# A change to a kernel

A Trainium2 kernel in Tile for eight cores. Each change is traced through the code before it is run; then its result is given, and at the end why.

## The inputs

From the reference program:

~~~python
D_MODEL = 1024
BATCH = 1
SEQ = 512
DEPTH = 2
CHUNK = 64
EPS = 1e-6
NEG_INF = -1e30
N_NORMS = 6
D_FF = 2816
FFN_RES = 0.5
ROPE_THETA = 10000.0
C_CONV = D_MODEL // 2
CONV_K = 31
H_DIFF = 4
HD_DIFF = 64
DV_DIFF = 2 * HD_DIFF
W_DIFF = H_DIFF * 2 * HD_DIFF
Q_BLOCK = 128
H_CH = 8
HD_CH = 64
W_CH = H_CH * HD_CH
PAST_CHUNKS = 8
BAND = (PAST_CHUNKS + 1) * CHUNK
REL_PAST_MAX = 256
REL_FUT_MAX = CHUNK - 1
N_REL = REL_PAST_MAX + REL_FUT_MAX + 1
N_BRANCH = 3
OFF_GLU = 0
OFF_DQ = OFF_GLU + 2 * C_CONV
OFF_DK = OFF_DQ + W_DIFF
OFF_DV = OFF_DK + W_DIFF
OFF_CQ = OFF_DV + W_DIFF
OFF_CK = OFF_CQ + W_CH
OFF_CV = OFF_CK + W_CH
OFF_GATE = OFF_CV + W_CH
D_IN = OFF_GATE + N_BRANCH * D_MODEL
kernel_name = "hybrid_gated_conv_diffattn_chunkattn_macaron"
_drawn_inputs = setup_float32
def setup_float32(seed: int = 0) -> dict:
    key = jax.random.key(0)
    ks = jax.random.split(key, 24)
    f32 = jnp.float32
    def w(k, shape, fan_in):
        return jax.random.normal(k, shape, f32) * fan_in ** -0.5
    x = jax.random.normal(ks[0], (BATCH, SEQ, D_MODEL), f32)
    norm_g = 1.0 + 0.05 * jax.random.normal(ks[1], (DEPTH, N_NORMS, D_MODEL), f32)
    ffn1_in = w(ks[2], (DEPTH, D_MODEL, 2 * D_FF), D_MODEL)
    ffn1_out = w(ks[3], (DEPTH, D_FF, D_MODEL), D_FF)
    w_in = w(ks[4], (DEPTH, D_MODEL, D_IN), D_MODEL)
    gate_b = 0.1 * jax.random.normal(ks[5], (DEPTH, N_BRANCH * D_MODEL), f32)
    conv_dw = w(ks[6], (DEPTH, CONV_K, C_CONV), CONV_K)
    conv_b = 0.02 * jax.random.normal(ks[7], (DEPTH, C_CONV), f32)
    conv_ln = jnp.stack([1.0 + 0.05 * jax.random.normal(ks[8], (DEPTH, C_CONV), f32),
                         0.02 * jax.random.normal(ks[9], (DEPTH, C_CONV), f32)], axis=1)
    w_conv_out = w(ks[10], (DEPTH, C_CONV, D_MODEL), C_CONV)
    diff_lambda = 0.1 * jax.random.normal(ks[11], (DEPTH, 4, HD_DIFF), f32)
    w_diff_out = w(ks[12], (DEPTH, W_DIFF, D_MODEL), W_DIFF)
    rel_bias = 0.2 * jax.random.normal(ks[13], (DEPTH, H_CH, N_REL), f32)
    w_chunk_out = w(ks[14], (DEPTH, W_CH, D_MODEL), W_CH)
    w_o = w(ks[15], (DEPTH, D_MODEL, D_MODEL), D_MODEL)
    ffn2_in = w(ks[16], (DEPTH, D_MODEL, 2 * D_FF), D_MODEL)
    ffn2_out = w(ks[17], (DEPTH, D_FF, D_MODEL), D_FF)
    return {"x": x, "norm_g": norm_g, "ffn1_in": ffn1_in, "ffn1_out": ffn1_out,
            "w_in": w_in, "gate_b": gate_b, "conv_dw": conv_dw, "conv_b": conv_b,
            "conv_ln": conv_ln, "w_conv_out": w_conv_out, "diff_lambda": diff_lambda,
            "w_diff_out": w_diff_out, "rel_bias": rel_bias, "w_chunk_out": w_chunk_out,
            "w_o": w_o, "ffn2_in": ffn2_in, "ffn2_out": ffn2_out}
def setup_float32(seed=0):
    import zlib
    import numpy as np
    out = dict(_drawn_inputs(seed))
    spreads = {}
    factors = {}
    for name, (base, spread) in spreads.items():
        noise = np.random.default_rng([zlib.crc32(name.encode()), seed]).standard_normal(out[name].shape)
        drawn = base * np.exp(spread * noise) if base else spread * noise
        out[name] = __import__('jax').numpy.asarray(drawn.astype(out[name].dtype))
    for name, factor in factors.items():
        out[name] = (out[name] * factor).astype(out[name].dtype)
    return out
def setup_inputs():
    return {k: jnp.asarray(v).astype(jnp.bfloat16) for k, v in setup_float32(0).items()}
~~~

## The kernel

This version passes the check below.

~~~python
import math
import numpy as np
import concourse.bass as bass
import concourse.tile as tile
from concourse import mybir
BF = mybir.dt.bfloat16
F32 = mybir.dt.float32
I32 = mybir.dt.int32
A = mybir.AluOpType
AF = mybir.ActivationFunctionType
AX = mybir.AxisListType
NCORE = 8
GROUPS = [list(range(NCORE))]
D = 1024
S = 512
NK = D // 128
DEPTH = 2
FF = 2816
FFC = FF // NCORE
FT = (128, 128, 96)
MB = 2
MT = S // MB
NS = 4
ST = S // NS
OT = ST // NCORE
EPS = 1e-6
NEG = -1e30
CONV_K = 31
NPAIR = 16
RK1, RK2, RF, RMAGIC = -3.14853568, 4.45648406, 0.43328845, 1597063007.0
ALL = ("core_a", "core_b", "hbm")
OFF_DQ, OFF_DK, OFF_DV = 1024, 1536, 2048
OFF_CQ, OFF_CK, OFF_CV, OFF_G = 2560, 3072, 3584, 4096
def input_shard_spec():
    return {
        "ffn1_out": (None, ALL, None),
        "ffn2_out": (None, ALL, None),
        "conv_dw": (None, None, ALL),
        "conv_b": (None, ALL),
        "w_conv_out": (None, None, ALL),
        "w_diff_out": (None, None, ALL),
        "w_chunk_out": (None, None, ALL),
        "rel_bias": (None, ALL, None),
        "w_o": (None, ALL, None),
    }
def _rope_tables():
    inv = (10000.0 ** (-np.arange(0, 64, 2, dtype=np.float32) / 64)).astype(np.float32)
    ang = np.arange(S, dtype=np.float32)[:, None] * inv[None, :]
    cos, sin = np.cos(ang).T, np.sin(ang).T
    return np.tile(cos, (4, 1)).astype(np.float32), np.tile(sin, (4, 1)).astype(np.float32)
def _rot_matrix():
    r = np.zeros((128, 128), np.float32)
    for b in (0, 64):
        for i in range(32):
            r[b + 32 + i, b + i] = -1.0
            r[b + i, b + 32 + i] = 1.0
    return r
def _diff_masks():
    m = np.zeros((2, 128, MT), np.float32)
    for u in range(2):
        q = (u * 128 + np.arange(128)) // 64
        k = np.arange(MT) // 64
        m[u][k[None, :] > q[:, None]] = NEG
    return m
def kernel(tc: tile.TileContext, ins: dict, outs: list) -> None:
    nc = tc.nc
    out = outs[0]
    eye = np.eye(128, dtype=np.float32)
    consts = np.concatenate([eye, eye[::-1], _rot_matrix()], axis=1)
    sel2 = np.concatenate([np.eye(64), np.eye(64)], axis=0)
    blk = np.kron(np.eye(2), np.ones((64, 64)))
    import ml_dtypes
    bfnp = ml_dtypes.bfloat16
    epsr = np.zeros((128, 2, 128), np.float32)
    for j, e in enumerate((D * EPS, 4 * D * EPS)):
        hi = np.float32(np.float32(e).astype(bfnp))
        epsr[0, j], epsr[1, j] = hi, e - hi
    consts = np.concatenate([consts, np.ones((128, 128)), blk / 512.0, sel2, epsr.reshape(128, 256)],
                            axis=1).astype(np.float32)
    c_dram = nc.inline_tensor(consts.astype(bfnp), name="c_mats")
    cosv, sinv = _rope_tables()
    cos_dram = nc.inline_tensor(cosv, name="c_cos")
    sin_dram = nc.inline_tensor(sinv, name="c_sin")
    msk_dram = nc.inline_tensor(_diff_masks().astype(bfnp), name="c_msk")
    ext_dram = [nc.dram_tensor(f"relext{l}", [1, 640], BF) for l in range(DEPTH)]
    from contextlib import ExitStack
    with ExitStack() as es:
        es.enter_context(nc.allow_non_contiguous_dma("strided parameter slices"))
        es.enter_context(nc.allow_low_precision("bf16 matmul operands"))
        cst = es.enter_context(tc.sbuf_pool(name="cst", bufs=1))
        wp = es.enter_context(tc.sbuf_pool(name="wp", bufs=1))
        sb = es.enter_context(tc.sbuf_pool(name="sb", bufs=2))
        ps = es.enter_context(tc.psum_pool(name="ps", bufs=8))
        def pt(shape=(128, 512), dt=F32, name="p"):
            return ps.tile(list(shape), dt, name=name, tag="p")
        xin = []
        for m in range(MB):
            t = sb.tile([128, 2, D], BF, name=f"xin{m}", tag=f"OG{m}", bufs=1)
            xin += [t[:, 0, :], t[:, 1, :]]
        cm = cst.tile([128, 7 * 128 + 64], BF, name="cm")
        par1 = cst.tile([104, 128], BF, name="par1")
        par2 = cst.tile([64, 128], BF, name="par2")
        xown = cst.tile([64, D], BF, name="xown")
        def load_x(i, eng=None):
            (eng or nc.scalar).dma_start(out=xin[i], in_=ins["x"][0, i * 128:(i + 1) * 128, :])
        load_x(0, nc.sync)
        load_x(1, nc.scalar)
        nc.sync.dma_start(out=par1[0:96, :], in_=ins["norm_g"][:, :, :].rearrange("l n (k c) -> (l n k) c", c=128))
        nc.scalar.dma_start(out=cm[:], in_=c_dram[:, :])
        pid = nc.sync.partition_id()
        gpid = nc.gpsimd.partition_id()
        apid = nc.scalar.partition_id()
        I = cm[:, 0:128]
        J = cm[:, 128:256]
        ROT = cm[:, 256:384]
        ONES = cm[:, 384:512]
        BLK = cm[:, 512:640]
        SEL2 = cm[:, 640:704]
        EPSR = [cm[0:2, 704:832], cm[0:2, 832:960]]
        wgu, wout, wmix, wa, wb, wc, wo = {}, {}, {}, {}, {}, {}, {}
        def load_now(pieces):
            for _, f, _ in pieces:
                f(nc.sync, pid)
        def load_ffn(l, which):
            w = wp.tile([128, NK, 2, FFC], BF, name=f"wgu{l}{which}", tag=f"wgu{which}")
            o = wp.tile([128, 3, D], BF, name=f"wout{l}{which}", tag=f"wout{which}")
            wgu[l, which], wout[l, which] = w, o
            src = ins[f"ffn{which}_in"][l].rearrange("(k p) c -> p k c", p=128)
            osrc = ins[f"ffn{which}_out"][l]
            res = []
            for gu in range(2):
                for kh in range(2):
                    res.append((1.1, lambda eng, p, gu=gu, kh=kh: eng.dma_start(
                        out=w[:, kh * 4:kh * 4 + 4, gu, :], in_=src[:, kh * 4:kh * 4 + 4, bass.ds(p * FFC + gu * FF, FFC)]), w[0:1, kh * 4, gu, 0:1]))
            res.append((1.6, lambda eng, p: eng.dma_start(out=o[:, 0:2, :], in_=osrc[0:256, :].rearrange("(k p) c -> p k c", p=128)), o[0:1, 0, 0:1]))
            res.append((0.6, lambda eng, p: eng.dma_start(out=o[0:96, 2, :], in_=osrc[256:352, :]), o[0:1, 2, 0:1]))
            return res
        MIXC = 1088
        def load_mix(l):
            w = wp.tile([128, NK, MIXC], BF, name=f"wmix{l}", tag="wmix")
            src = ins["w_in"][l].rearrange("(k p) c -> p k c", p=128)
            pieces = [
                (0, lambda p: p * 64, 64), (64, lambda p: p * 64 + 512, 64),
                (128, lambda p: (p // 2) * 128 + OFF_DQ, 128), (256, lambda p: (p // 2) * 128 + OFF_DK, 128),
                (384, lambda p: p * 64 + OFF_CQ, 64), (448, lambda p: p * 64 + OFF_CK, 64),
                (512, lambda p: (p // 2) * 128 + OFF_DV, 128), (640, lambda p: p * 64 + OFF_CV, 64),
                (704, lambda p: p * 128 + OFF_G, 128), (832, lambda p: p * 128 + OFF_G + 1024, 128),
                (960, lambda p: p * 128 + OFF_G + 2048, 128),
            ]
            wmix[l] = w
            a = wp.tile([128, NCORE, 128], BF, name=f"wa{l}", tag="wa")
            c = wp.tile([128, NCORE, 128], BF, name=f"wc{l}", tag="wc")
            b = wp.tile([128, 4, 128], BF, name=f"wb{l}", tag="wb")
            o = wp.tile([128, D], BF, name=f"wo{l}", tag="wo")
            wa[l], wb[l], wc[l], wo[l] = a, b, c, o
            res = []
            for (of, st, n) in pieces:
                res.append((n * 0.0115, lambda eng, p, of=of, st=st, n=n: eng.dma_start(out=w[:, :, of:of + n], in_=src[:, :, bass.ds(st(p), n)]), w[0:1, 0, of:of + 1]))
            res.append((0.7, lambda eng, p: eng.dma_start(out=b[:], in_=ins["w_diff_out"][l].rearrange("(h p) c -> p h c", p=128)), b[0:1, 0, 0:1]))
            for h in range(2):
                res.append((0.7, lambda eng, p, h=h: eng.dma_start(out=a[h * 64:h * 64 + 64], in_=ins["w_conv_out"][l].rearrange("(s p) c -> p s c", p=64)), a[h * 64:h * 64 + 1, 0, 0:1]))
                res.append((0.7, lambda eng, p, h=h: eng.dma_start(out=c[h * 64:h * 64 + 64], in_=ins["w_chunk_out"][l].rearrange("(s p) c -> p s c", p=64)), c[h * 64:h * 64 + 1, 0, 0:1]))
            res.append((0.8, lambda eng, p: eng.dma_start(out=o[:], in_=ins["w_o"][l]), o[0:1, 0:1]))
            return res
        wq = []
        def pump(us, after=None):
            while wq and us > 0:
                t, f, first_el = wq[0][1].pop(0)
                if after is not None:
                    nc.vector.tensor_copy(first_el, gate_src(after))
                f(nc.sync, pid)
                us -= t
                if not wq[0][1]:
                    wq.pop(0)
        def gate_src(t):
            ap = t[0:1]
            while len(ap.shape) > 2:
                ap = ap[:, 0]
            return ap[:, 0:1]
        def flush(key):
            while any(k == key for k, _ in wq):
                pump(0.1)
        cosk = cst.tile([128, S], F32, name="cosk")
        sink = cst.tile([128, S], F32, name="sink")
        maskd = cst.tile([128, MT], BF, name="maskd")
        lamv = cst.tile([128, DEPTH, 4, 64], BF, name="lamv")
        rb = cst.tile([1, DEPTH, 320], BF, name="rb")
        nc.gpsimd.memset(par2[32:64, :], 0.0)
        nc.gpsimd.dma_start(out=rb[:], in_=ins["rel_bias"][:, :, :].rearrange("l o r -> o l r"))
        xrows = ins["x"][0].rearrange("(j r t) d -> j r t d", r=NCORE, t=OT)
        for j in range(NS):
            nc.gpsimd.dma_start(out=xown[j * OT:(j + 1) * OT, :], in_=xrows[j, bass.ds(gpid, 1)].squeeze(0))
        for l in range(DEPTH):
            nc.scalar.dma_start(out=par1[96 + 3 * l:99 + 3 * l, :],
                                in_=ins["gate_b"][l, :].rearrange("(g c) -> g c", g=3)[:, bass.ds(apid * 128, 128)])
        for h in range(2):
            nc.gpsimd.dma_start(out=par1[102:104, h * 64:h * 64 + 64], in_=ins["conv_b"][:, :])
            nc.gpsimd.dma_start(out=par2[0:32, h * 64:h * 64 + 64],
                                in_=ins["conv_ln"][:, :, :].rearrange("l t (s c) -> (l t s) c", c=64))
        for l in range(DEPTH):
            nc.gpsimd.dma_start(out=par2[32 + 16 * l:48 + 16 * l, 0:64], in_=ins["conv_dw"][l, 0:31:2, :])
            nc.gpsimd.dma_start(out=par2[32 + 16 * l:47 + 16 * l, 64:128], in_=ins["conv_dw"][l, 1:31:2, :])
        Bt = [cst.tile([128, 512], BF, name=f"Bt{l}") for l in range(DEPTH)]
        for l in range(DEPTH):
            ext = cst.tile([1, 640], BF, name=f"ext{l}")
            nc.gpsimd.tensor_copy(ext[:, 0:256], rb[:, l, 319:320].to_broadcast([1, 256]))
            nc.gpsimd.tensor_copy(ext[:, 255:575], rb[:, l, ::-1])
            nc.gpsimd.tensor_copy(ext[:, 575:640], rb[:, l, 0:1].to_broadcast([1, 65]))
            nc.gpsimd.dma_start(out=ext_dram[l][:, :], in_=ext[:])
        for l in range(DEPTH):
            base = ext_dram[l][0:1, 0:512]
            nc.gpsimd.dma_start(out=Bt[l][:], in_=bass.AP(tensor=base.tensor, offset=base.offset, ap=[[1, 128], [1, 512]]))
            nc.gpsimd.memset(Bt[l][64:128, 448:512], NEG)
        first = load_ffn(0, 1)
        load_now(first[:4])
        load_x(2, nc.sync)
        load_x(3, nc.sync)
        load_now(first[4:])
        nc.sync.dma_start(out=cosk[:], in_=cos_dram[:, :])
        nc.sync.dma_start(out=sink[:], in_=sin_dram[:, :])
        nc.sync.dma_start(out=maskd[:], in_=msk_dram[bass.ds(pid % 2, 1), :, :].squeeze(0))
        nc.sync.dma_start(out=lamv[:].rearrange("p l a d -> p (l a d)"),
                            in_=ins["diff_lambda"][:, :, :].rearrange("l a d -> (l a d)").partition_broadcast(128))
        first = load_mix(0)
        load_now(first[:4])
        wq.append(((0, "mix"), first[4:]))
        wq.append(((0, 2), load_ffn(0, 2)))
        clock = [0.0]
        def mm(o, lhsT, rhs, start, stop, share=1, **kw):
            n = 1
            for d in rhs.shape[1:]:
                n *= d
            clock[0] += max(n, 40) / 1950.0 / share
            nc.tensor.matmul(o, lhsT, rhs, start=start, stop=stop, **kw)
        def tp(o, i_, ident):
            clock[0] += 0.066
            nc.tensor.transpose(o, i_, ident)
        def now(lat=0.0):
            return clock[0] + lat
        def run(threads):
            live = [[0.0, -1, i, g] for i, g in enumerate(threads)]
            def at(e):
                return e[0]() if callable(e[0]) else e[0]
            while live:
                times = [(at(e), e) for e in live]
                ready = [e for t, e in times if t <= clock[0] + 1e-9]
                if not ready:
                    clock[0] = min(t for t, _ in times)
                    assert clock[0] < 1e8
                    continue
                e = min(ready, key=lambda e: (e[1], e[2]))
                try:
                    e[0], e[1] = next(e[3])
                except StopIteration:
                    live.remove(e)
        def rsqrt(v, shape, name, bufs=2):
            y = sb.tile(shape, F32, name=f"{name}y", tag=f"{name}y", bufs=bufs)
            a = sb.tile(shape, F32, name=f"{name}a", tag=f"{name}a", bufs=bufs)
            nc.vector.tensor_scalar(y[:].bitcast(I32), v.bitcast(I32), -0.5, RMAGIC, op0=A.mult, op1=A.add)
            nc.vector.tensor_tensor(a[:], y[:], y[:], op=A.mult)
            nc.vector.tensor_tensor(a[:], a[:], v, op=A.mult)
            nc.vector.scalar_tensor_tensor(a[:], a[:], RK1, a[:], op0=A.add, op1=A.mult)
            nc.vector.scalar_tensor_tensor(y[:], a[:], RK2, y[:], op0=A.add, op1=A.mult)
            return y
        hT = [None] * MB
        hc = [None] * MB
        xres = [None] * NS
        ssx = [None] * NS
        g0T = [None] * NS
        gcol = cst.tile([128, DEPTH, 6, NK], F32, name="gcol")
        def prologue(j):
            G = sb.tile([128, NK, ST], BF, name=f"g0T{j}", tag=f"g0T{j}", bufs=1)
            xi = xin[j]
            hx = sb.tile([128, D], BF, name=f"hx{j}", tag=f"rs{j}", bufs=1)
            ss = sb.tile([128, 1], F32, name="ssx", tag="ssx")
            sq = sb.tile([128, D], BF, name="sqx", tag=("hc0", "hc1", "rs0", "rs1")[j], bufs=1)
            if j % 2 == 0:
                nc.scalar.activation(sq[:], xi, AF.Square, accum_out=ss[:])
            else:
                nc.vector.scalar_tensor_tensor(sq[:], xi, 1.0, xi, op0=A.mult, op1=A.mult, accum_out=ss[:])
            v = sb.tile([128, 1], F32, name="vx", tag="vx")
            nc.vector.tensor_scalar(v[:], ss[:], D * EPS, None, op0=A.add)
            r = rsqrt(v[:], [128, 1], "rx")
            nc.vector.tensor_scalar(hx[:], xi, r[:], None, op0=A.mult)
            yield now(0.0), 0
            for kq in range(2):
                p = pt([128, 4, ST], BF, name="ps_p")
                for k in range(4):
                    kk = kq * 4 + k
                    tp(p[:, k, :], hx[:, kk * 128:(kk + 1) * 128], I)
                nc.vector.tensor_tensor(G[:, kq * 4:kq * 4 + 4, :], p[:],
                                        gcol[:, 0, 0, kq * 4:kq * 4 + 4].unsqueeze(2).to_broadcast([128, 4, ST]), op=A.mult)
            g0T[j] = G
        gb05 = cst.tile([128, DEPTH, 3], F32, name="gb05")
        cbias = cst.tile([128, DEPTH], F32, name="cbias")
        lnp = cst.tile([128, DEPTH, 2, NCORE], F32, name="lnp")
        dwt = cst.tile([128, DEPTH, NPAIR], BF, name="dwt")
        nlam = cst.tile([128, DEPTH], F32, name="nlam")
        Dg = [cst.tile([128, NPAIR, 64], BF, name=f"Dg{l}") for l in range(DEPTH)]
        def params_a():
            pp1 = pt([128, 1024], BF, name="ps_pp1")
            tp(pp1[:, 0:96], par1[0:96, :], I[0:96, 0:96])
            gsrc = pp1[:, 0:96].rearrange("p (l n k) -> p l n k", l=DEPTH, n=6)
            for n, f in ((0, 32.0), (1, 16.0), (2, 32.0), (3, 32.0), (4, 32.0), (5, 16.0)):
                nc.vector.tensor_scalar(gcol[:, :, n, :], gsrc[:, :, n, :], f * RF, None, op0=A.mult)
        def params_b():
            pxo = pt([128, NK, NS * OT], BF, name="ps_pxo")
            for k in range(NK):
                tp(pxo[:, k, :], xown[:, k * 128:(k + 1) * 128], I[0:64, 0:64])
            sq = sb.tile([128, NK, NS * OT], BF, name="sqxo", tag="sqxo", bufs=1)
            nc.scalar.activation(sq[:], pxo[:], AF.Square)
            for j in range(NS):
                xres[j] = sb.tile([128, NK, OT], F32, name=f"xres{j}", tag=f"xres{j}")
                nc.vector.tensor_copy(xres[j][:], pxo[:, :, j * OT:(j + 1) * OT])
            ssx0 = cst.tile([128, NS, OT], F32, name="ssx0")
            p = pt(name="ps_x")
            sumsq_mm(p[:, 0:NS * OT], sq, 0)
            nc.vector.tensor_copy(ssx0[:].rearrange("p j t -> p (j t)"), p[:, 0:NS * OT])
            for j in range(NS):
                ssx[j] = ssx0[:, j]
        def params_c():
            pp2 = pt([128, 1024], BF, name="ps_pp2")
            tp(pp2[:, 0:104], par1[:, :], I[0:104, 0:104])
            tp(pp2[:, 104:168], par2[:, :], I[0:64, 0:64])
            nc.vector.tensor_scalar(gb05[:], pp2[:, 96:102].rearrange("p (l g) -> p l g", l=DEPTH), 0.5, None, op0=A.mult)
            nc.vector.tensor_copy(cbias[:], pp2[:, 102:104])
            lsrc = pp2[:, 104:136].rearrange("p (l t s) -> p l t s", l=DEPTH, t=2)
            for t, f in ((0, 0.5 * RF), (1, 0.5)):
                nc.vector.tensor_scalar(lnp[:, :, t], lsrc[:, :, t], f, None, op0=A.mult)
            nc.vector.tensor_scalar(dwt[:], pp2[:, 136:168].rearrange("p (l t) -> p l t", l=DEPTH), 0.5, None, op0=A.mult)
            for l in range(DEPTH):
                nc.gpsimd.tensor_tensor(Dg[l][:], SEL2.unsqueeze(1).to_broadcast([128, NPAIR, 64]),
                                        dwt[:, l, :].unsqueeze(2).to_broadcast([128, NPAIR, 64]), op=A.mult)
            lpr = cst.tile([128, DEPTH, 2, 64], F32, name="lpr")
            lsum = cst.tile([128, DEPTH, 2], F32, name="lsum")
            lexp = cst.tile([128, DEPTH, 2], F32, name="lexp")
            nc.vector.tensor_tensor(lpr[:], lamv[:, :, 0::2, :], lamv[:, :, 1::2, :], op=A.mult)
            nc.vector.tensor_reduce(lsum[:], lpr[:], axis=AX.X, op=A.add)
            nc.scalar.activation(lexp[:], lsum[:], AF.Exp)
            for l in range(DEPTH):
                li = 0.8 - 0.6 * math.exp(-0.3 * l)
                nc.vector.scalar_tensor_tensor(nlam[:, l:l + 1], lexp[:, l, 1:2], -li, lexp[:, l, 0:1], op0=A.add, op1=A.subtract)
        Z, KD, CK, VB = {}, {}, {}, {}
        for l in range(DEPTH):
            Z[l] = cst.tile([128, S + 32], BF, name=f"Z{l}")
            KD[l] = cst.tile([128, S], BF, name=f"KD{l}")
            CK[l] = cst.tile([64, S], BF, name=f"CK{l}")
            VB[l] = cst.tile([128, 4, 192], BF, name=f"VB{l}")
        def hk(m, k):
            return hT[m][:, :, k, :]
        def hks(j, l, which, k):
            if l == 0 and which == 1:
                return g0T[j][:, k, :]
            s = j % 2
            return hT[j // 2][:, s * NCORE:(s + 1) * NCORE, k, :]
        def send_partials(j, P):
            R = sb.tile([128, NCORE, NK, OT], BF, name=f"rs{j}", tag=f"rs{j}", bufs=1)
            with tc.collective(replica_groups=GROUPS, shared_outs=[R[:]], sems=1, stream=f"s{j}") as cc:
                inc = cc.remote_dma_broadcast_einops(R[:], P[:], remote_sem=cc.sems[0], rearrange="R p S k t -> S p R k t")
                cc.wait_inc(cc.sems[0], inc, acquire=[R[:]])
            return R
        def sumsq_mm(o, sq, eps=None):
            n = o.shape[1]
            if eps is not None:
                mm(o, EPSR[eps], ONES[0:2, 0:n], start=True, stop=False)
            for k in range(NK):
                mm(o, ONES, sq[:, k], start=(eps is None and k == 0), stop=(k == NK - 1))
        def bc(col):
            return col.unsqueeze(2).to_broadcast([128, NK, OT])
        def post(j, P, gpost, gpre):
            m, s = j // 2, j % 2
            R = send_partials(j, P)
            x = xres[j]
            last = gpre is None
            if not last:
                xgp = sb.tile([128, NK, OT], F32, name=f"xgp{j}", tag=f"xgp{j}", bufs=1)
                nc.gpsimd.tensor_tensor(xgp[:], x[:], bc(gpre), op=A.mult)
            yield now(2.6), 0
            Y = pt(name=f"ps_Y{j}")
            for r_ in range(NCORE):
                mm(Y[:, 0:NK * OT], I, R[:, r_].rearrange("p k t -> p (k t)"), start=(r_ == 0), stop=(r_ == NCORE - 1))
            Yv = Y[:, 0:NK * OT].rearrange("p (k t) -> p k t", t=OT)
            sq = sb.tile([128, NK, OT], BF, name=f"sq{j}", tag=f"sq{j}", bufs=1)
            nc.scalar.activation(sq[:], Yv, AF.Square)
            yg = sb.tile([128, NK, OT], F32, name=f"yg{j}", tag=f"yg{j}", bufs=1)
            nc.vector.tensor_tensor(yg[:], Yv, bc(gpost), op=A.mult)
            pump(1.0, yg)
            if not last:
                cross = sb.tile([128, NK, 2, OT], BF, name=f"cr{j}", tag=f"cr{j}", bufs=1)
                nc.vector.tensor_tensor(cross[:, :, 0, :], x[:], yg[:], op=A.mult)
                nc.scalar.activation(cross[:, :, 1, :], yg[:], AF.Square)
                ygg = sb.tile([128, NK, OT], F32, name=f"ygg{j}", tag=f"ygg{j}", bufs=1)
                nc.gpsimd.tensor_tensor(ygg[:], yg[:], bc(gpre), op=A.mult)
            yield now(0.5), 0
            ps1 = pt(name=f"ps_n{j}")
            sumsq_mm(ps1[:, 0:OT], sq, 1)
            r = rsqrt(ps1[:, 0:OT], [128, OT], f"r{j}")
            rb_ = r[:].unsqueeze(1).to_broadcast([128, NK, OT])
            if last:
                nc.vector.tensor_tensor(yg[:], yg[:], rb_, op=A.mult)
                nc.vector.tensor_tensor(xfin[m][:, :, s, :], x[:], yg[:], op=A.add)
                return
            yield now(0.3), 0
            pq = pt(name=f"ps_q{j}")
            sumsq_mm(pq[:, 0:2 * OT], cross)
            nc.gpsimd.tensor_tensor(ygg[:], ygg[:], rb_, op=A.mult)
            nc.gpsimd.tensor_tensor(xgp[:], xgp[:], ygg[:], op=A.add)
            st = sb.tile([128, 3, OT], F32, name=f"st{j}", tag=f"st{j}")
            nc.vector.tensor_tensor(st[:, 0], pq[:, OT:2 * OT], r[:], op=A.mult)
            nc.vector.scalar_tensor_tensor(st[:, 1], pq[:, 0:OT], 2.0, r[:], op0=A.mult, op1=A.mult)
            nc.vector.tensor_tensor(st[:, 0], st[:, 0], r[:], op=A.mult)
            nc.vector.tensor_tensor(st[:, 1], st[:, 1], ssx[j], op=A.add)
            nc.vector.tensor_tensor(st[:, 2], st[:, 0], st[:, 1], op=A.add)
            ssx[j] = st[:, 2]
            r2 = rsqrt(st[:, 2], [128, OT], f"r{j}")
            yield now(2.7), 0
            h = sb.tile([128, NK, OT], BF, name=f"h{j}", tag=f"h{j}")
            nc.vector.tensor_tensor(h[:], xgp[:], r2[:].unsqueeze(1).to_broadcast([128, NK, OT]), op=A.mult)
            if s == 0:
                hT[m] = sb.tile([128, 2 * NCORE, NK, OT], BF, name=f"hT{m}", tag=f"hT{m}", bufs=1)
            G = hT[m][:, s * NCORE:(s + 1) * NCORE]
            with tc.collective(replica_groups=GROUPS, shared_outs=[G], sems=1, stream=f"s{j}") as cc:
                inc = cc.remote_dma_broadcast_einops(G, h[:], remote_sem=cc.sems[0], repeat="R p k t -> S p R k t")
                cc.wait_inc(cc.sems[0], inc, acquire=[G])
            xn = sb.tile([128, NK, OT], F32, name=f"xres{j}", tag=f"xres{j}")
            nc.gpsimd.tensor_tensor(yg[:], yg[:], rb_, op=A.mult)
            nc.gpsimd.tensor_tensor(xn[:], x[:], yg[:], op=A.add)
            xres[j] = xn
            yield now(2.6), 1
        def evac_partials(p, P, jq):
            nc.scalar.activation(P[:, :, 4 * jq:4 * jq + 4, :].rearrange("p s j t -> p j s t"),
                                 p[:].rearrange("p (j s t) -> p j s t", j=4, t=OT), AF.Copy)
        def ffn(j, l, which):
            w, wo_ = wgu[l, which], wout[l, which]
            hid = sb.tile([128, 3, ST], BF, name=f"hid{j}", tag=f"hid{j}", bufs=1)
            def proj_in(o, gu, i):
                n = FT[i]
                for k in range(NK):
                    mm(o, w[:, k, gu, i * 128:i * 128 + n], hks(j, l, which, k), start=(k == 0), stop=(k == NK - 1))
            def glu(n, a, b, pg, pu_):
                t = sb.tile([128, 2 * ST], BF, name="ft", tag="ft")
                s_ = sb.tile([128, 2 * ST], F32, name="fs", tag="fs")
                nn = (b - a) * ST
                nc.scalar.activation(t[0:n, 0:nn], pg, AF.Tanh, scale=0.5)
                nc.vector.scalar_tensor_tensor(s_[0:n, 0:nn], t[0:n, 0:nn], 1.0, pg, op0=A.add, op1=A.mult)
                if pu_ is not None:
                    nc.vector.tensor_tensor(hid[0:n, a:b, :].rearrange("p i t -> p (i t)"), s_[0:n, 0:nn], pu_, op=A.mult)
                return s_
            p2 = pt(name=f"ps_fa{j}")
            proj_in(p2[0:96, 0:ST], 0, 2)
            proj_in(p2[0:96, ST:2 * ST], 1, 2)
            glu(96, 2, 3, p2[0:96, 0:ST], p2[0:96, ST:2 * ST])
            yield now(), 1
            pg = pt(name=f"ps_fg{j}")
            for i in range(2):
                proj_in(pg[:, i * ST:(i + 1) * ST], 0, i)
            s_ = glu(128, 0, 2, pg[:, 0:2 * ST], None)
            if l == 0 and which == 1:
                pump(2.5, s_)
            yield now(), 1
            pu = pt(name=f"ps_fu{j}")
            for i in range(2):
                proj_in(pu[:, i * ST:(i + 1) * ST], 1, i)
            nc.vector.tensor_tensor(hid[:, 0:2, :].rearrange("p i t -> p (i t)"), s_[:, 0:2 * ST], pu[:, 0:2 * ST], op=A.mult)
            yield now(0.6), 1
            P = sb.tile([128, NCORE, NK, OT], BF, name=f"P{j}", tag=f"P{j}", bufs=1)
            for jq in range(2):
                p = pt(name=f"ps_fo{j}")
                for q in range(4):
                    jj = 4 * jq + q
                    for i in (2, 0, 1):
                        n = FT[i]
                        mm(p[:, q * ST:(q + 1) * ST], wo_[0:n, i, jj * 128:(jj + 1) * 128], hid[0:n, i, :],
                           start=(i == 2), stop=(i == 1))
                evac_partials(p, P, jq)
                if jq == 0:
                    yield now(), 1
            return P
        def proj(m, l, o, n):
            p = pt(name=f"ps_proj{m}_{o}")
            for k in range(NK):
                mm(p[0:n, 0:MT], wmix[l][:, k, o:o + n], hk(m, k), start=(k == 0), stop=(k == NK - 1))
            return p
        def softmax(sp, nk, name):
            nm = sb.tile([128, 1], F32, name=f"{name}nm", tag=f"{name}nm")
            nc.vector.tensor_reduce(nm[:], sp[:, 0:nk], axis=AX.X, op=A.max, negate=True)
            e = sb.tile([128, 512], BF, name=f"{name}e", tag=f"{name}e")
            sm = sb.tile([128, 1], F32, name=f"{name}s", tag=f"{name}s")
            nc.scalar.activation(e[:, 0:nk], sp[:, 0:nk], AF.Exp, bias=nm[:], accum_out=sm[:])
            return e, sm
        def transposed(a, nk, da, eng, b_=None, db=None):
            p = pt([128, 4, 128], name="ps_tr")
            nb = nk // 128
            for b in range(nb):
                mm(p[:, b, :], a[:, b * 128:(b + 1) * 128], da, start=True, stop=b_ is None)
                if b_ is not None:
                    mm(p[:, b, :], b_[:, b * 128:(b + 1) * 128], db, start=False, stop=True)
            t = sb.tile([128, 4, 128], BF, name="aT", tag="aT", bufs=3)
            if eng == 0:
                nc.vector.tensor_copy(t[:, 0:nb], p[:, 0:nb])
            else:
                nc.scalar.activation(t[:, 0:nb], p[:, 0:nb], AF.Copy)
            return t
        def mixer(m, l):
            t0 = m * MT
            li = 0.8 - 0.6 * math.exp(-0.3 * l)
            cfac = 1.0 - li
            T = sb.tile([128, 3, MT], BF, name="T", tag="T")
            hcm = sb.tile([128, NK, MT], BF, name=f"hc{m}", tag=f"hc{m}", bufs=1)
            def gate(g):
                p = proj(m, l, 704 + g * 128, 128)
                nc.scalar.activation(T[:, g, :], p[:, 0:MT], AF.Tanh, scale=0.5, bias=gb05[:, l, g:g + 1])
            p = proj(m, l, 0, 128)
            tg = sb.tile([64, MT], BF, name="tg", tag="tg")
            nc.scalar.activation(tg[:], p[64:128, 0:MT], AF.Tanh, scale=0.5)
            nc.vector.scalar_tensor_tensor(Z[l][0:64, 30 + t0:30 + t0 + MT], tg[:], 1.0, p[0:64, 0:MT], op0=A.add, op1=A.mult)
            nc.vector.tensor_copy(Z[l][64:128, 29 + t0:29 + t0 + MT], Z[l][0:64, 30 + t0:30 + t0 + MT])
            z_rdy = now(1.4)
            pump(1.0, Z[l][64:128, 29 + t0:29 + t0 + MT])
            yield now(), 1
            for s_ in range(2):
                nc.gpsimd.tensor_copy(hcm[:, :, s_ * ST:(s_ + 1) * ST].rearrange("p k (r t) -> p r k t", t=OT),
                                      hT[m][:, s_ * NCORE:(s_ + 1) * NCORE])
            pqk = pt([128, 2, MT], name=f"ps_qk{m}")
            for j, o in enumerate((128, 256)):
                for k in range(NK):
                    mm(pqk[:, j, :], wmix[l][:, k, o:o + 128], hk(m, k), start=(k == 0), stop=(k == NK - 1))
            qc = sb.tile([128, 2, MT], BF, name="qc", tag="qc")
            qs = sb.tile([128, 2, MT], BF, name="qs", tag="qs")
            nc.vector.tensor_tensor(qc[:], pqk[:], cosk[:, t0:t0 + MT].unsqueeze(1).to_broadcast([128, 2, MT]), op=A.mult)
            nc.vector.tensor_tensor(qs[:], pqk[:], sink[:, t0:t0 + MT].unsqueeze(1).to_broadcast([128, 2, MT]), op=A.mult)
            rope_t = now(1.5)
            yield max(now(), z_rdy), 1
            cv = pt(name=f"ps_cv{m}")
            for t in range(NPAIR):
                for h in range(2):
                    st = t0 + h * 128 + 2 * t
                    mm(cv[h * 64:h * 64 + 64, 0:128], Dg[l][:, t, :], Z[l][:, st:st + 128],
                       start=(t == 0), stop=(t == NPAIR - 1), share=2)
            zp = sb.tile([128, NCORE, 16], BF, name="zp", tag="zp")
            nc.scalar.activation(zp[:].rearrange("p s t -> p (s t)"), cv[:, 0:128], AF.Identity, bias=cbias[:, l:l + 1])
            ZR = sb.tile([128, NCORE, 16], BF, name=f"ZR{m}", tag=f"ZR{m}", bufs=1)
            with tc.collective(replica_groups=GROUPS, shared_outs=[ZR[:]], sems=1, stream=f"z{m}") as cc:
                inc = cc.remote_dma_broadcast_einops(ZR[:], zp[:], remote_sem=cc.sems[0], rearrange="R p S t -> S p R t")
                cc.wait_inc(cc.sems[0], inc, acquire=[ZR[:]])
            z_t = now()
            pc = proj(m, l, 384, 128)
            CQ = sb.tile([64, MT], BF, name="CQ", tag="CQ")
            nc.scalar.activation(CQ[:], pc[0:64, 0:MT], AF.Copy, scale=0.125)
            nc.scalar.activation(CK[l][:, t0:t0 + MT], pc[64:128, 0:MT], AF.Copy)
            yield max(now(), rope_t), 1
            pr = pt([128, 2, MT], name=f"ps_pr{m}")
            for j in range(2):
                mm(pr[:, j, :], I, qc[:, j, :], start=True, stop=False)
                mm(pr[:, j, :], ROT, qs[:, j, :], start=False, stop=True)
            Q = sb.tile([128, 128], BF, name="Q", tag="Q")
            nc.scalar.activation(Q[:], pr[:, 0, bass.ds((apid % 2) * 128, 128)], AF.Copy, scale=0.125)
            nc.scalar.activation(KD[l][:, t0:t0 + MT], pr[:, 1, :], AF.Copy)
            rot_t = now(0.8)
            yield now(), 1
            cs = []
            for qt in range(2):
                g = 2 * m + qt
                nk = 128 * (g + 1)
                s_ = pt(name=f"ps_s{m}")
                mm(s_[:, 0:nk], J, Bt[l][:, (3 - g) * 128:512], start=True, stop=False)
                mm(s_[:, 0:nk], CQ[:, qt * 128:(qt + 1) * 128], CK[l][:, 0:nk], start=False, stop=True)
                e, sm = softmax(s_, nk, f"c{qt}")
                r = sb.tile([128, 1], F32, name=f"c{qt}r", tag=f"c{qt}r")
                nc.vector.reciprocal(r[:], sm[:])
                dg = sb.tile([128, 128], BF, name=f"dg{qt}", tag=f"dg{qt}")
                nc.vector.tensor_scalar(dg[:], I, r[:], None, op0=A.mult)
                cs.append((e, dg))
            cs_t = now(2.2)
            yield max(now(), rot_t), 0
            pay = sb.tile([128, 2, 128], BF, name="pay", tag="pay")
            nk = MT * (m + 1)
            sp = [pt(name=f"ps_d0{m}"), pt(name=f"ps_d1{m}")]
            for c in range(2):
                mm(sp[c][:, 0:nk], Q[c * 64:c * 64 + 64, :], KD[l][c * 64:c * 64 + 64, 0:nk], start=True, stop=False, share=2)
            for c in range(2):
                mm(sp[c][:, t0:t0 + MT], I, maskd[:], start=False, stop=True)
            e0, s0 = softmax(sp[0], nk, "d0")
            e1, s1 = softmax(sp[1], nk, "d1")
            r1 = sb.tile([128, 1], F32, name="d1r", tag="d1r")
            nc.vector.reciprocal(r1[:], s1[:])
            nc.vector.scalar_tensor_tensor(r1[:], r1[:], s0[:], nlam[:, l:l + 1], op0=A.mult, op1=A.mult)
            dd = sb.tile([128, 128], BF, name="dd", tag="dd")
            nc.vector.tensor_scalar(dd[:], I, r1[:], None, op0=A.mult)
            s0sq = sb.tile([128, 1], F32, name="s0sq", tag="s0sq")
            nc.vector.scalar_tensor_tensor(s0sq[:], s0[:], EPS / (cfac * RF) ** 2, s0[:], op0=A.mult, op1=A.mult)
            ds_t = now(2.8)
            yield now(), 1
            pv = pt(name=f"ps_pv{m}")
            for tt in range(2):
                for k in range(NK):
                    mm(pv[:, tt * 192:(tt + 1) * 192], hcm[:, k, tt * 128:(tt + 1) * 128], wmix[l][:, k, 512:704],
                       start=(k == 0), stop=(k == NK - 1))
            nc.scalar.activation(VB[l][:, 2 * m:2 * m + 2, :].rearrange("p a c -> p (a c)"), pv[:, 0:384], AF.Copy)
            yield now(), 1
            gate(0)
            yield max(now(), z_t + 3.2), 0
            zsq = sb.tile([128, NCORE, 16], BF, name="zsq", tag="zsqs")
            nc.scalar.activation(zsq[:], ZR[:], AF.Square)
            pst = pt([128, 2, 16], name=f"ps_st{m}")
            for s in range(NCORE):
                mm(pst[:, 0, :], BLK, ZR[:, s, :], start=(s == 0), stop=(s == NCORE - 1))
            yield now(0.2), 0
            for s in range(NCORE):
                mm(pst[:, 1, :], BLK, zsq[:, s, :], start=(s == 0), stop=(s == NCORE - 1))
            zm = sb.tile([128, 16], F32, name="zm", tag="zm")
            var = sb.tile([128, 16], F32, name="var", tag="var")
            nc.vector.tensor_copy(zm[:], pst[:, 0, :])
            nc.vector.tensor_tensor(var[:], zm[:], zm[:], op=A.mult)
            nc.vector.tensor_tensor(var[:], pst[:, 1, :], var[:], op=A.subtract)
            nc.vector.tensor_scalar(var[:], var[:], 0.0, EPS, op0=A.max, op1=A.add)
            zr = rsqrt(var[:], [128, 16], "zr")
            zc = sb.tile([128, NCORE, 16], F32, name="zcs", tag="zcs")
            nc.vector.tensor_tensor(zc[:], ZR[:], zm[:].unsqueeze(1).to_broadcast([128, NCORE, 16]), op=A.subtract)
            nc.vector.tensor_tensor(zc[:], zc[:], zr[:].unsqueeze(1).to_broadcast([128, NCORE, 16]), op=A.mult)
            nc.vector.tensor_tensor(zc[:], zc[:], lnp[:, l, 0, :].unsqueeze(2).to_broadcast([128, NCORE, 16]), op=A.mult)
            nc.vector.tensor_tensor(zc[:], zc[:], lnp[:, l, 1, :].unsqueeze(2).to_broadcast([128, NCORE, 16]), op=A.add)
            zt = sb.tile([128, NCORE, 16], F32, name="zts", tag="zts")
            nc.scalar.activation(zt[:], zc[:], AF.Tanh)
            zs = sb.tile([128, NCORE, 16], BF, name="zss", tag="zss")
            nc.vector.scalar_tensor_tensor(zs[:], zt[:], 1.0, zc[:], op0=A.add, op1=A.mult)
            ZS = sb.tile([128, NCORE, NCORE, 16], BF, name=f"ZS{m}", tag=f"ZG{m}", bufs=1)
            with tc.collective(replica_groups=GROUPS, shared_outs=[ZS[:]], sems=1, stream=f"z{m}") as cc:
                inc = cc.remote_dma_broadcast_einops(ZS[:], zs[:], remote_sem=cc.sems[0], repeat="R p s t -> S p R s t")
                cc.wait_inc(cc.sems[0], inc, acquire=[ZS[:]])
            zs_t = now(4.0 + 3.4)
            yield max(now(), cs_t), 0
            aTs = [transposed(cs[qt][0], 128 * (2 * m + qt + 1), cs[qt][1], 1) for qt in range(2)]
            yield max(now(), ds_t), 0
            aT = transposed(e0, nk, I, 1, e1, dd)
            poc_t = now(0.5)
            yield now(), 1
            gate(1)
            yield max(now(), poc_t), 0
            poc = pt(name=f"ps_oc{m}")
            for b in range(2 * m + 2):
                for qt in range(2):
                    g = 2 * m + qt
                    if b <= g:
                        mm(poc[qt * 64:qt * 64 + 64, 0:128], VB[l][:, b, 128:192], aTs[qt][:, b, :],
                           start=(b == 0), stop=(b == g), share=2)
            nc.vector.tensor_copy(pay[:, 1, :], poc[:, 0:128])
            po = pt(name=f"ps_po{m}")
            for b in range(nk // 128):
                mm(po[:, 0:128], aT[:, b, :], VB[l][:, b, 0:128], start=(b == 0), stop=(b == nk // 128 - 1))
            osq = sb.tile([128, 128], BF, name="osq", tag="osq")
            oss = sb.tile([128, 1], F32, name="oss", tag="oss")
            nc.scalar.activation(osq[:], po[:, 0:128], AF.Square, accum_out=oss[:])
            ov = sb.tile([128, 1], F32, name="ov", tag="ov")
            nc.vector.scalar_tensor_tensor(ov[:], oss[:], 1.0 / (128 * (cfac * RF) ** 2), s0sq[:], op0=A.mult, op1=A.add)
            orr = rsqrt(ov[:], [128, 1], "od")
            on = sb.tile([128, 128], BF, name="on", tag="on")
            nc.vector.tensor_scalar(on[:], po[:, 0:128], orr[:], None, op0=A.mult)
            po_t = now(2.2)
            yield now(), 1
            gate(2)
            yield max(now(), po_t), 0
            pot = pt([128, 1024], BF, name=f"ps_ot{m}")
            tp(pot[:, 0:128], on[:], I)
            nc.scalar.activation(pay[:, 0, :], pot[:, 0:128], AF.Copy)
            OG = sb.tile([128, NCORE, 2, 128], BF, name=f"OG{m}", tag=f"OG{m}", bufs=1)
            with tc.collective(replica_groups=GROUPS, shared_outs=[OG[:]], sems=1, stream=f"s{m}") as cc:
                inc = cc.remote_dma_broadcast_einops(OG[:], pay[:], remote_sem=cc.sems[0], repeat="R p b t -> S p R b t")
                cc.wait_inc(cc.sems[0], inc, acquire=[OG[:]])
            og_t = now(3.4)
            yield max(now(), zs_t), 0
            mx = sb.tile([128, MT], F32, name="mx", tag="mx", bufs=1)
            mb_ = sb.tile([128, MT], F32, name="mb_", tag="mb_", bufs=1)
            mc = sb.tile([128, MT], F32, name="mc", tag="mc", bufs=1)
            mix = sb.tile([128, MT], BF, name="mix", tag="mix")
            def half_proj(w, src):
                ph = [pt(name="ps_h0"), pt(name="ps_h1")]
                for s in range(NCORE):
                    for h in range(2):
                        mm(ph[h][:, 0:128], w[h * 64:h * 64 + 64, s, :], src(h, s), start=(s == 0), stop=(s == NCORE - 1), share=2)
                return ph
            def gated(o, g, ph):
                for h in range(2):
                    nc.vector.scalar_tensor_tensor(o[:, h * 128:(h + 1) * 128], T[:, g, h * 128:(h + 1) * 128], 1.0, ph[h][:, 0:128],
                                                   op0=A.add, op1=A.mult)
            gated(mx, 0, half_proj(wa[l], lambda h, s: ZS[h * 64:h * 64 + 64, :, s, :]))
            yield max(now(), og_t), 0
            pb = pt(name=f"ps_pb{m}")
            for h in range(4):
                mm(pb[:, 0:MT], wb[l][:, h, :], OG[:, 2 * h:2 * h + 2, 0, :], start=(h == 0), stop=(h == 3))
            nc.vector.scalar_tensor_tensor(mb_[:], T[:, 1, :], 1.0, pb[:, 0:MT], op0=A.add, op1=A.mult)
            nc.vector.tensor_tensor(mb_[:], mx[:], mb_[:], op=A.add)
            gated(mc, 2, half_proj(wc[l], lambda h, s: OG[h * 64:h * 64 + 64, s, 1, :]))
            nc.vector.tensor_tensor(mix[:], mc[:], mb_[:], op=A.add)
            yield now(1.3), 0
            for s_ in range(2):
                P = sb.tile([128, NCORE, NK, OT], BF, name=f"P{2 * m + s_}", tag=f"P{2 * m + s_}", bufs=1)
                for jq in range(2):
                    p = pt(name=f"ps_wo{m}")
                    for q in range(4):
                        jj = 4 * jq + q
                        mm(p[:, q * ST:(q + 1) * ST], wo[l][:, jj * 128:(jj + 1) * 128], mix[:, s_ * ST:(s_ + 1) * ST],
                           start=True, stop=True)
                    evac_partials(p, P, jq)
                mixP[m, l, s_] = P
        mixP = {}
        nready = {}
        xfin = [sb.tile([128, NK, 2, OT], BF, name=f"xf{m}", tag=f"xf{m}", bufs=1) for m in range(MB)]
        def finish(m):
            p = pt([128, 2, 128], BF, name="ps_p")
            for k in range(NK):
                q, k2 = k // 2, k % 2
                mm(p[q * 32:q * 32 + 32, k2, :], xfin[m][:, k].rearrange("p s t -> p (s t)"), I, start=True, stop=True, is_transpose=True)
            f = sb.tile([128, 256], BF, name="fo", tag="fo")
            nc.vector.tensor_copy(f[:], p[:].rearrange("p a b -> p (a b)"))
            FG = sb.tile([128, NCORE, 256], BF, name=f"FG{m}", tag=f"OG{m}", bufs=1)
            with tc.collective(replica_groups=GROUPS, shared_outs=[FG[:]], sems=1, stream=f"s{2 * m}") as cc:
                inc = cc.remote_dma_broadcast_einops(FG[:], f[:], remote_sem=cc.sems[0], repeat="R p c -> S p R c")
                cc.wait_inc(cc.sems[0], inc, acquire=[FG[:]])
            ov = out[0, m * MT:(m + 1) * MT, :].rearrange("(s r t) d -> s t r d", s=2, t=OT)
            for q in range(4):
                for s_ in range(2):
                    eng = nc.sync if s_ == 0 else nc.scalar
                    eng.dma_start(out=ov[s_, :, :, q * 256:(q + 1) * 256], in_=FG[q * 32 + s_ * OT:q * 32 + (s_ + 1) * OT])
        finished = {}
        def stage_done(l, what):
            finished[l, what] = finished.get((l, what), 0) + 1
            if finished[l, what] == (MB if what == "mix" else NS) and l + 1 < DEPTH:
                if what == "mix":
                    wq.append(((l + 1, what), load_mix(l + 1)))
                else:
                    wq.append(((l + 1, what), load_ffn(l + 1, what)))
        def joined(key, n):
            return lambda: 0.0 if nready.get(key, 0) >= n else 1e9
        def mark(key):
            nready[key] = nready.get(key, 0) + 1
        def stream(j):
            m, s = j // 2, j % 2
            yield 3.0 * j, 0
            if j:
                yield from prologue(j)
                yield now(1.6), 1
            for l in range(DEPTH):
                flush((l, 1))
                P = yield from ffn(j, l, 1)
                stage_done(l, 1)
                yield from post(j, P, gcol[:, l, 1, :], gcol[:, l, 2, :])
                mark(("h", m, l))
                if s == 0:
                    yield joined(("h", m, l), 2), 1
                    flush((l, "mix"))
                    yield from mixer(m, l)
                    stage_done(l, "mix")
                    mark(("mix", m, l))
                else:
                    yield joined(("mix", m, l), 1), 0
                yield from post(j, mixP[m, l, s], gcol[:, l, 3, :], gcol[:, l, 4, :])
                flush((l, 2))
                P = yield from ffn(j, l, 2)
                stage_done(l, 2)
                yield from post(j, P, gcol[:, l, 5, :], gcol[:, l + 1, 0, :] if l + 1 < DEPTH else None)
            mark(("x", m))
            if s == 1:
                yield joined(("x", m), 2), 0
                yield now(2.2), 0
                finish(m)
        def setup():
            yield 2.5, 0
            params_b()
            for l in range(DEPTH):
                nc.gpsimd.memset(Z[l][:], 0.0)
            yield 16.0, 0
            params_c()
        with tc.manual_schedule(engines={mybir.EngineType.PE, mybir.EngineType.Pool}):
            params_a()
            for _ in prologue(0):
                pass
            run([stream(j) for j in range(NS)] + [setup()])
~~~

## The check

Each version is built for the chip and then run in the instruction-level simulator with its race detector on. The run must end, and the outputs must be finite and agree with the reference within bounds. A version can fail by a data race, a semaphore race, a deadlock, NaN or inf, wrong values, a read of memory that it has not written, or a refusal by the build. The simulator fills memory that was never written with NaN and refuses most reads of bytes that still belong to an earlier tile. Tile gives a tile its slot at its first write; tiles of one tag take their slots in the order in which the code first writes them, while other ready work may be reordered; a deadlock over slots is found when the kernel is built.

## Change 1, to the kernel above

~~~diff
--- before.py
+++ after.py
@@ -237,6 +237,7 @@
             nc.tensor.transpose(o, i_, ident)
         def now(lat=0.0):
             return clock[0] + lat
+        prog = {}
         def run(threads):
             live = [[0.0, -1, i, g] for i, g in enumerate(threads)]
             def at(e):
@@ -248,7 +249,7 @@
                     clock[0] = min(t for t, _ in times)
                     assert clock[0] < 1e8
                     continue
-                e = min(ready, key=lambda e: (e[1], e[2]))
+                e = min(ready, key=lambda e: (e[1], prog.get(e[2], 0), e[2]))
                 try:
                     e[0], e[1] = next(e[3])
                 except StopIteration:
@@ -741,6 +742,7 @@
                 yield from prologue(j)
                 yield now(1.6), 1
             for l in range(DEPTH):
+                prog[j] = 3 * l
                 flush((l, 1))
                 P = yield from ffn(j, l, 1)
                 stage_done(l, 1)
@@ -748,6 +750,7 @@
                 mark(("h", m, l))
                 if s == 0:
                     yield joined(("h", m, l), 2), 1
+                    prog[j] = 3 * l + 1
                     flush((l, "mix"))
                     yield from mixer(m, l)
                     stage_done(l, "mix")
@@ -755,6 +758,7 @@
                 else:
                     yield joined(("mix", m, l), 1), 0
                 yield from post(j, mixP[m, l, s], gcol[:, l, 3, :], gcol[:, l, 4, :])
+                prog[j] = 3 * l + 2
                 flush((l, 2))
                 P = yield from ffn(j, l, 2)
                 stage_done(l, 2)
~~~

### Trace

1. Hunks in order.
 - `prog = {}`: an empty dict, read at build time only.
 - The `run` key becomes `(e[1], prog.get(e[2], 0), e[2])`: priority, then progress, then index. This changes the order in which generator steps are emitted, so it touches every PE and Pool instruction, every tag and `hT`, `KD`, `CK`, `VB`, `Z`.
 - `prog[j] = 3 * l` before ffn1, for all four streams.
 - `prog[j] = 3 * l + 1` inside `if s == 0:`, so streams 0 and 2 only.
 - `prog[j] = 3 * l + 2` before ffn2, for all four.

2. Names: `prog` is defined in the enclosing function before `run` and `stream`; item assignment needs no nonlocal. The setup thread, index 4, reads the default 0. This part is sound.

3. Start-up: could prologue slots reorder? `sqx` of prologue 2 shares tag `rs0` with `hx0` and later `R`. Until some stream leaves its first ffn and post, every progress value is 0, so the key reduces to the old one. Streams begin at 0, 3, 6 and 9 and the prologues are emitted as before. Stream 0 sets 1 only after `joined(("h", m, l), 2)`. Nothing moves here.

4. Could mixer 1 overtake mixer 0 and read `KD`, `CK`, `VB` or `Z` columns not yet written? Each stream's ffn costs about 48 × 128 / 1950 = 3.15 plus 1.6 of modelled time, and streams 0 to 3 run ffn1 in index order, so mixer 0 becomes ready roughly 9 units ahead. Both mixers carry 3l+1 and the index then favours stream 0. No overtaking is seen.

5. Weight queues: `wmix[1]` exists only after two `stage_done(0, "mix")` calls, and `wgu[1, 1]` after four `stage_done(0, 1)` calls. Favouring the laggard makes these earlier relative to their users. No new KeyError appears.

6. Streams 0 and 1 after mixer 0, layer 0. Stream 0 holds prog 1, stream 1 still holds prog 0, because the 3l+1 line is under `s == 0`. Does anything need stream 0 before stream 1? In `post`: `if s == 0: hT[m] = sb.tile(...)`, then both use `G = hT[m][:, s * NCORE:(s + 1) * NCORE]`. So stream 0 must reach that step first.

7. Run it. At clock c the mixer ends; stream 0 calls `mark(("mix", m, l))`, enters `post(0)` without a yield, sends and yields `now(2.6), 0`, giving c+2.6. Next, stream 1 is ready (`joined` gives 0.0), with key (0, 0, 1), the smallest available; it enters `post(1)` at the same clock and yields c+2.6 too.

8. When both are ready: stream 0 has (0, 1, 0), stream 1 has (0, 0, 1). Stream 1 wins; the old key chose stream 0. Stream 1 emits its eight Y matmuls, 8 × 128 / 1950 = 0.525, and becomes ready at a+1.025. Stream 0 follows and is ready no earlier than a+1.55. Stream 1 then leads through the 0.5, 0.3 and 2.7 waits, being both earlier and winning ties.

9. Stream 1 thus reaches the `h` step first. With s = 1 it allocates nothing, and `hT[0]` is still the tile from the ffn1 post. Its broadcast fills entries 8:16 of that old tile. About half a unit later stream 0 executes `hT[0] = sb.tile(...)`, a new tile of tag `hT0`, `bufs=1`, and broadcasts into entries 0:8 only.

10. Is entries 8:16 of the new tile written by anyone before use? Stream 1 resumes 2.6 later at priority 1, after stream 0's priority-0 step, and `ffn(1, 0, 2)` reads `hT[j // 2][:, s * NCORE:(s + 1) * NCORE, k, :]` with s = 1. `hks` looks up `hT[0]` at that time, so it is the new tile, half unwritten. The slot holds the old tile's bytes there. No write exists for Tile to order the matmul after.

11. Deadlock first? The old tile's write by stream 1 precedes the new tile's first write, and all the mixer's reads of the old tile were emitted earlier, so the slot can be released. Streams 2 and 3 repeat the same pattern with `hT[1]`. The `aT` tag with three buffers keeps mixer order by step 4.

12. Ranking: the read of the unwritten half of `hT0` in stream 1's first ffn2 is decided by build-time emission order, so it holds on every schedule. The simulator should refuse it as bytes still belonging to the earlier tile; wrong values would only come if it let them through. Forecast: fails as a read of another tile's data.

Verdict before the run: it reads memory that it has not written, or goes out of bounds (chance of passing: 4 in 100).

### Result

The version read memory that it had not written, or went out of bounds.

~~~text
concourse.bass_interp.WorkerFailure: Worker process crashed during simulation: 1 (exit code 1), 2 (exit code 1), 3 (exit code 1), 7 (exit code 1)
Worker 1 raised RuntimeError: Attempt to read data for sbuf tensor hT0_1922 (id: 296) accessed memory that's potentially conflicting with
- hT0_696 (line 421, id: 113)
~~~

## Trying a fix

Steps 6 to 10 found it: `hT0_1922` is the later tile, `hT0_696` (line 421) the earlier one. Stream 1 needs the mixer's progress value. `post` must also enforce pair order, since starving stream 1's `ffn` until stream 0 replaces `hT[m]` is the same slip.

~~~diff
--- before.py
+++ after.py
@@ -372,4 +372,5 @@
             m, s = j // 2, j % 2
             R = send_partials(j, P)
+            mark(("in", j))
             x = xres[j]
             last = gpre is None
@@ -416,4 +417,6 @@
             r2 = rsqrt(st[:, 2], [128, OT], f"r{j}")
             yield now(2.7), 0
+            yield joined(("out", j - 1) if s else ("in", j + 1), nready["in", j]), 0
+            mark(("out", j))
             h = sb.tile([128, NK, OT], BF, name=f"h{j}", tag=f"h{j}")
             nc.vector.tensor_tensor(h[:], xgp[:], r2[:].unsqueeze(1).to_broadcast([128, NK, OT]), op=A.mult)
@@ -758,4 +761,5 @@
                 else:
                     yield joined(("mix", m, l), 1), 0
+                    prog[j] = 3 * l + 1
                 yield from post(j, mixP[m, l, s], gcol[:, l, 3, :], gcol[:, l, 4, :])
                 prog[j] = 3 * l + 2
~~~

Stream 0 now replaces `hT[m]` only after its partner has entered the same post, so the partner's `ffn` reads are emitted; the partner broadcasts only after that replacement. The two gates form no cycle. The progress key stays. Remaining risk lies in other effects of the new order: slots of `fs` or PSUM held across steps, or a weight queue reached early. These look bounded, since each stream's first step after a progress change is short. Chance of passing: 84 in 100.

The patched version passed the check.

The pass confirms that gates plus progress line remove the refused read; the patched version was not run on a chip. It cures the fault and keeps the key. In layer 0's first post the gates also hold the even stream's first allocation of `hT[m]` until the partner has entered its own post. The partner's `ffn` there reads `g0T` and needs no such order. By the code the gates alone force both orders whatever the key, so the try's "Stream 1 needs the mixer's progress value" is too strong. Neither the progress line nor the gates were tested alone, and no run showed the starved `ffn`.

## Why change 1 failed

The rule comes from `post` and `hks`: `hT[m]` is a handle looked up when a step is emitted. The even stream replaces it and the odd stream fills only its own half, so the replacement has to be emitted before the partner's fill and after the partner's reads of the earlier tile. Before the change, the index tie-break let the even stream lead.

Harm on a chip is not shown. Tag `hT0` has one buffer, so entries 8:16 of the new tile lie on the bytes that stream 1 has just broadcast into the old tile, which is the data those matmuls need. The count announced with `acquire=[G]` is waited for by accesses of the old tile, however, and no write in the new tile orders the matmuls after it.

The trace in hindsight. The forecast was right. Steps 6 to 10 decided it, and they hold: the uneven progress values, the tie won by stream 1, and the replacement after stream 1's broadcast.

Step 4's "costs about 48 × 128 / 1950 = 3.15 plus 1.6" stands: the 1.6 is the 8 × 3 = 24 output matmuls of 128 columns, 24 × 128 / 1950 = 1.58. Its "roughly 9 units ahead" is an estimate that no run shows.

Step 7's 2.6 and step 8's 0.525 recompute. The first result settles that the build finds no slot deadlock first, as step 11 expected. The patched version's pass shows none under the added gates either.

To carry over. When a change alters the emission order of generator threads, look for a shared handle that one thread replaces and another only fills, and check that under the new key the replacement is still emitted before the other thread's fill and after its reads of the earlier object.
